# A change to a kernel

A Trainium2 kernel in raw Bass. Each change is traced through the code before it is run; then its result is given, and at the end why.

## The inputs

From the reference program:

~~~python
D_MODEL = 1024
BATCH = 1
SEQ = 512
DEPTH = 2
CHUNK = 64
N_A_LAYERS = DEPTH // 2
N_B_LAYERS = DEPTH - N_A_LAYERS
MLA_HEADS = 8
Q_LORA = 384
KV_LORA = 256
NOPE_DIM = 128
ROPE_DIM = 64
V_DIM = 128
ROPE_THETA = 10000.0
Q_BLOCK = 128
B_HEADS = 16
B_HEAD_DIM = 64
LEFT_CHUNKS = 8
BAND = (LEFT_CHUNKS + 1) * CHUNK
MAX_REL = 256
REL_TABLE = MAX_REL + CHUNK
D_FF = -(-8 * D_MODEL // (3 * 256)) * 256
EPS = 1e-6
DEPTH_2 = 1
N_HEADS = 8
HEAD_DIM = 64
N_KV_GROUPS = 2
HEADS_PER_GROUP = N_HEADS // N_KV_GROUPS
ATTN_WIDTH = N_HEADS * HEAD_DIM
KV_WIDTH = N_KV_GROUPS * HEAD_DIM
CMP_BLOCK = 32
CMP_STRIDE = 16
CMP_HIDDEN = 128
SEL_BLOCK = 64
SEL_TOP = 16
WINDOW = 512
Q_CHUNK = 64
FORCE_BONUS = 1.0e4
NEG_INF = -1.0e30
CONV_CH = 512
CONV_WIDTH = 31
FFN_DIM = 2816
FFN_CONV_WIDTH = 3
NORM_EPS = 1e-6
IN_SIZES = (ATTN_WIDTH, KV_WIDTH, KV_WIDTH, KV_WIDTH, KV_WIDTH, KV_WIDTH, KV_WIDTH,
            3 * N_HEADS, 2 * CONV_CH, 2 * D_MODEL)
N_IN = sum(IN_SIZES)
def setup_inputs(seed=0):
    out = dict(first_inputs(seed))
    for name, value in second_inputs(seed + 1).items():
        if name != "x":
            out[name + "_2"] = value
    return out
def setup_inputs(seed=0):
    import zlib
    import numpy as np
    out = dict(_drawn_inputs(seed))
    spreads = {}
    factors = {'norm1_g_2': 4.783,
     'cmp_pe_k_2': 8.0,
     'cmp_pe_v_2': 7.585,
     'cmp_k_w1_2': 5.377,
     'cmp_k_w2_2': 5.47,
     'conv_dw_b_2': 8.0,
     'conv_ln_g_2': 5.845,
     'conv_ln_b_2': 22.098,
     'norm2_g_2': 2.827,
     'ffn_dw_b_2': 7.447}
    for name, (base, spread) in spreads.items():
        noise = np.random.default_rng([zlib.crc32(name.encode()), seed]).standard_normal(out[name].shape)
        drawn = base * np.exp(spread * noise) if base else spread * noise
        out[name] = __import__('jax').numpy.asarray(drawn.astype(out[name].dtype))
    for name, factor in factors.items():
        out[name] = (out[name] * factor).astype(out[name].dtype)
    return out
~~~

## The kernel

This version passes the check below. Parts that the changes do not touch are left out, as marked.

~~~python
import numpy as np
import concourse.bass as bass
from concourse import mybir
from concourse.alu_op_type import AluOpType as ALU
F32 = mybir.dt.float32
F32R = mybir.dt.float32r
I32 = mybir.dt.int32
ACT = mybir.ActivationFunctionType
AX = mybir.AxisListType
P = 128
T = 512
D = 1024
KD = D // P
FF = 2816
KF = FF // P
QL, KVL = 384, 256
HEADS_A, NOPE, ROPE = 8, 128, 64
PAIRS_B = 8
PAIRS_C = 4
QT = T // P
EPS = 1e-6
# ... lines 22 to 27 left out
HUGE = 3.0e38
# ... lines 29 to 31 left out
    at = 0
# ... lines 33 to 37 left out
def weight_units(w):
    def tile(name, m, ks):
        return [(name, k, [(m * P, (m + 1) * P)]) for k in range(ks)]
    def ffn_units(gate, up, down):
        for j in range(KF):
            yield tile(gate, j, KD)
            yield tile(up, j, KD)
        for half in range(2):
            for kk in range(KF // 2):
# ... lines 47 to 56 stand in the diff
            kn = lambda h: [("mla_ukv", k, [(h * 256, h * 256 + 128)]) for k in range(2)]
            v = lambda h: [("mla_ukv", k, [(h * 256 + 128, h * 256 + 256)]) for k in range(2)]
            qr = [("mla_uq", k, [(h * 192 + 128, h * 192 + 192) for h in (h0, h1)]) for k in range(3)]
            yield q(h0) + q(h1)
            yield qr + kn(h0)
            yield kn(h1) + v(h0) + v(h1)
        for m in range(KD):
            yield tile("mla_o", m, KD)
        yield from ffn_units("gate0", "up0", "down0")
        for p in range(PAIRS_B):
            yield tile("kv", KD + p, KD)
            yield tile("kv", p, KD)
# ... lines 69 to 105 left out
    stream = np.zeros((n, P, KD * P), np.float32)
# ... lines 107 to 109 left out
    return stream
def column_map(items):
    at, where = 0, {}
    for name, n in items:
        where[name] = (at, n)
        at += n
    return where, at
GAINS = [("pre0", 8), ("post0", 8), ("fpre0", 8), ("fpost0", 8), ("gq", 3), ("gkv", 2), ("kvsrc", 8),
         ("pre1", 8), ("post1", 8), ("fpre1", 8), ("fpost1", 8), ("norm1", 8), ("norm2", 8), ("final", 8),
# ... lines 119 to 126 stand in the diff
    def put(name, a):
        at, n = CONST_AT[name]
        c[:, at:at + n] = np.asarray(a, np.float32).reshape(P, n)
    q = np.arange(P)[:, None]
    j = np.arange(T)[None, :]
    put("ident", np.eye(P))
    put("ones", np.ones((P, P)))
    put("eps", np.full(P, EPS))
    put("maskA", np.where((q < CHUNK) & (j >= T - CHUNK), MASKED, 0.0))
    dist = q + (T - P) - j
# ... lines 137 to 147 left out
class Signal:
    def __init__(self, nc, name, unit=1):
        self.sem, self.unit, self.value, self.after, self.known = nc.alloc_semaphore(name), unit, 0, {}, False
    def done(self, *keys):
        self.value += self.unit
        for key in keys:
            self.after[key] = self.value
        return self.sem, self.unit
    def at(self, key):
        return self.sem, self.after[key] if self.known else 1
    def again(self):
        self.value, self.known = 0, True
class Count:
    def wait_ge(self, sem, value):
        return self
    def then_inc(self, sem, value):
        return self
# ... lines 165 to 168 left out
def build(nc, x_in, pos_in, stream, gains_in, consts_in, rel_in, w1_in, out):
    n_units = weight_units(None)[0]
    KB = 1024
    def sb(name, shape, offset, dt=F32):
        return nc.alloc_sbuf_tensor_at(name, shape, dt, offset=offset)
    X = 16512
    HH, HL = X + 16 * KB, X + 32 * KB
    WR = X + 48 * KB
    Y = WR + 24 * KB
# ... lines 178 to 180 left out
    hh = sb("hh", [P, KD, T], HH, F32R)
    hl = sb("hl", [P, KD, T], HL, F32R)
    raw = [sb(f"raw{j}", [P, 1024], WR + 4 * KB * j) for j in range(2)]
# ... lines 184 to 191 left out
    cqh = sb("cqh", [P, 5, T], R2, F32R)
    cql = sb("cql", [P, 5, T], R2 + 10 * KB, F32R)
    krope = sb("krope", [P, T], R2 + 20 * KB)
    cosT = sb("cosT", [P, T], R2 + 22 * KB)
    sinT = sb("sinT", [P, T], R2 + 24 * KB)
    probsA = [sb(f"probsA{j}", [P, 1280], R2 + 26 * KB + 5 * KB * j) for j in range(2)]
    swapA = sb("swapA", [P, T], R2 + 36 * KB)
    maskA = sb("maskA", [P, T], R2 + 38 * KB)
# ... lines 200 to 223 left out
    probsC = [sb("probsC0", [P, 1280], C + 4 * KB), sb("probsC1", [P, 1280], R4)]
    kcz = sb("kcz", [P, 2, 2, 32], C + 14 * KB)
    zpad = [sb(f"zpad{j}", [P, TAPS - 1 + T], (Y, R4)[j]) for j in range(2)]
    zc = sb("zc", [P, 4, T], Y + 4 * KB)
# ... lines 228 to 239 stand in the diff
    vcb = [sb(f"vcb{g}", [64, P], Y + 13 * KB + 512 * g) for g in range(2)]
    hid = [sb(f"hid{j}", [P, 64], C3 + 896 + 256 * j) for j in range(2)]
    rel = sb("rel", [16, 640], Y)
    assert C3 + 896 + 512 <= 229344
    bias_dram = nc.dram_tensor("bias_scratch", (16, P, T), F32, kind="Internal").ap()
    rel_dram = nc.dram_tensor("rel_scratch", (16, 640), F32, kind="Internal").ap()
    bank = [nc.alloc_psum_tensor(f"bank{j}", [P, T], F32) for j in range(8)]
    def cc(name, a=0, n=None):
        o, w = CONST_AT[name]
        return cst[:, o + a:o + a + (w if n is None else n)]
    def gg(name, k=0, n=1):
# ... lines 251 to 258 stand in the diff
    w1_got = [Signal(nc, f"w1_loaded{j}", 16) for j in range(2)]
    out_put = Signal(nc, "out_stored", 16)
    w_hi, w_lo = Signal(nc, "weight_high"), Signal(nc, "weight_low")
    proj, summed = Signal(nc, "projected"), Signal(nc, "summed")
    scored, turned, mixed = Signal(nc, "scored"), Signal(nc, "transposed"), Signal(nc, "mixed")
# ... lines 264 to 273 stand in the diff
    slot, before, last_in = [], [], {}
    for u in range(n_units):
        own = [(n, i) for n in FIRST for i, d in enumerate(((-4, 0), (-3, 1), (3,))) if u - FIRST[n] in d]
        if own:
            j = own[0]
            at = R + KB * OWN_AT[j[0]][j[1]]
            slot.append(slot[last_in[j]] if j in last_in else
                        (sb(f"own_hi{u}", [P, 1024], at, F32R), sb(f"own_lo{u}", [P, 1024], at + 4 * KB, F32R)))
        else:
            j = min((0, 1), key=lambda i: last_in.get(i, -1))
            slot.append((whi[j], wlo[j]))
        before.append(last_in.get(j))
        last_in[j] = u
    def own_slot_free(e, u):
        for n, b in FIRST.items():
            i = {-4: 1, -3: 3, 3: 5}.get(u - b)
            if i is not None and n in ("B", "C"):
                e.wait_ge(*proj.at(("unit", b - 11 + i)))
            elif i is not None and n == "F1":
# ... lines 293 to 301 stand in the diff
        turn["act"] += 1
        if u >= n_units:
            return
        e.wait_ge(*raw_in[u % 2].at(u))
        if before[u] is not None:
            e.wait_ge(*proj.at(("unit", before[u])))
# ... lines 308 to 330 stand in the diff
    ORDER = (0, 2, 1, 3)
    PO = {0: 0, 1: 128, 2: 384, 3: 768}
    GROUPS = ((0, (0, 2)), (1, (1,)), (2, (3,)))
    def W(t):
        return (t + 1) * P
    def pe_scores(e, g, n, pieces):
        b, tiles = GROUPS[g]
        for t in tiles:
            for i, (qf, kf) in enumerate(pieces):
                mm = e.matmul(bank[b][:, SPOT[t][1]:SPOT[t][1] + W(t)], qf[:, t * P:(t + 1) * P], kf[:, 0:W(t)],
                              start=i == 0, stop=i == len(pieces) - 1)
        mm.then_inc(*scored.done((n, g)))
    def dve_min(e, n, t, pb, st, bias, scale):
        b, c = SPOT[t]
        e.tensor_tensor_reduce(out=pb[:, PO[t]:PO[t] + W(t)], in0=bank[b][:, c:c + W(t)], in1=bias[:, T - W(t):T],
                               scale=-scale, scalar=HUGE, op0=ALU.add, op1=ALU.min,
                               accum_out=stat[:, st + t:st + t + 1]).then_inc(*stats.done((n, "min", t)))
    def dve_mins(e, n, pb, st, bias, scale):
        e.wait_ge(*scored.at((n, 0)))
        dve_min(e, n, 0, pb, st, bias, scale)
        dve_min(e, n, 2, pb, st, bias, scale)
        e.wait_ge(*scored.at((n, 1)))
        dve_min(e, n, 1, pb, st, bias, scale)
        e.wait_ge(*scored.at((n, 2)))
        dve_min(e, n, 3, pb, st, bias, scale)
    def act_exp(e, n, pb, st, order=ORDER):
        for t in order:
            r = pb[:, PO[t]:PO[t] + W(t)]
            e.wait_ge(*stats.at((n, "min", t)))
            e.activation(r, r, ACT.Exp, scale=-1.0, bias=stat[:, st + t:st + t + 1],
                         accum_out=stat[:, st + 4 + t:st + 5 + t]).then_inc(*expd.done((n, t)))
    def dve_normalise(e, n, pb, st, gate=None, order=ORDER):
        r = stat[:, st + 8:st + 12]
        e.wait_ge(*expd.at((n, order[-1])))
        e.reciprocal(r, stat[:, st + 4:st + 8]).then_inc(*stats.done((n, "inv")))
        e.wait_ge(*stats.at((n, "inv")))
        if gate is not None:
            e.tensor_tensor(r, r, gate, ALU.mult).then_inc(*stats.done((n, "gated")))
            e.wait_ge(*stats.at((n, "gated")))
        for t in order:
            v = pb[:, PO[t]:PO[t] + W(t)]
            e.tensor_scalar(v, v, stat[:, st + 8 + t:st + 9 + t], None, ALU.mult).then_inc(*normed.done((n, t)))
# ... lines 373 to 386 left out
    def act_spread(e, n, tiles, banks=(5, 6)):
        for t in tiles:
            b = turn_bank("turn_act", banks)
            e.wait_ge(*turned.at((n, t)))
            e.activation(PT[:, 0:t + 1, t * P:(t + 1) * P], bank[b][:, 0:W(t)].rearrange("p (k c) -> p k c", c=P),
                         ACT.Copy).then_inc(*spread.done((n, t)))
# ... lines 393 to 398 left out
    def pe_token_major(e, n, src, banks=(5, 6)):
# ... lines 400 to 407 left out
    def act_token_major(e, n, dst, banks=(5, 6)):
        b = turn_bank("turn_act", banks)
        e.wait_ge(*turned.at(n))
        e.activation(dst[:, :, :], bank[b][:, :].rearrange("p (k c) -> p k c", c=P), ACT.Copy).then_inc(*spread.done(n))
    def dve_scale(e, bk, r, dst, key):
        e.tensor_tensor(dst, bank[bk][:, :], r[:, :], ALU.mult).then_inc(*evicted.done(key))
    def act_square(e, dst, src, key):
        e.activation(dst[:, :], src, ACT.Square).then_inc(*squared.done(key))
    def pe_sum(e, bk, src, first, last, key):
        e.matmul(bank[bk][:, :], ones, src, start=first, stop=last).then_inc(*summed.done(key))
    def dve_mean(e, r, bk, n, key):
        e.wait_ge(*summed.at(key))
        e.tensor_scalar(r[:, :], bank[bk][:, :], 1.0 / n, EPS, ALU.mult, ALU.add).then_inc(*stats.done((key, "mean")))
    def act_root(e, r, key):
        e.wait_ge(*stats.at((key, "mean")))
        e.activation(r[:, :], r[:, :], ACT.Sqrt).then_inc(*made.done((key, "root")))
    def dve_inverse(e, r, key):
        e.wait_ge(*made.at((key, "root")))
        e.reciprocal(r[:, :], r[:, :]).then_inc(*stats.done((key, "inv")))
    def dve_low(e, lo, src, gain, hi, key):
        e.wait_ge(*high.at(key))
        e.scalar_tensor_tensor(lo, src, gain, hi.bitcast(F32), ALU.mult, ALU.subtract).then_inc(*low.done(key))
    TWO_PI = 2 * np.pi
    c1 = float(np.float32(6.28125))
    c2 = float(np.float32(np.round((TWO_PI - c1) * 2 ** 21) / 2 ** 21))
# ... lines 433 to 446 stand in the diff
        elif n in (3, 10):
            op = e.tensor_scalar(kk_[:, :], kk_[:, :], MAGIC, None, ALU.add)
# ... lines 449 to 560 stand in the diff
        for a in range(4):
            b = a ^ 1
            e.activation(swapA[32 * a:32 * a + 32, :], src[32 * b:32 * b + 32, :], ACT.Copy).then_inc(*made.done((key, "swap", a)))
    def rope_dve(e, key, src, dst):
        e.wait_ge(*made.at((key, "swap", 3)))
        e.tensor_tensor(swapA[:, :], swapA[:, :], sinT[:, :], ALU.mult).then_inc(*formed.done((key, "sin")))
        e.tensor_tensor(src[:, :], src[:, :], cosT[:, :], ALU.mult).then_inc(*formed.done((key, "cos")))
        e.wait_ge(*formed.at((key, "cos")))
        e.tensor_tensor(dst[:, :], src[:, :], swapA[:, :], ALU.add).then_inc(*formed.done(key))
    UNIT_A = (("q0", 0, 3, 0), ("q1", 0, 3, 1)), (("qr", 0, 3, 0), ("k0", 3, 2, 1)), (("k1", 3, 2, 0), ("v0", 3, 2, 1), ("v1", 3, 2, 0))
    BEFORE_A = {"q0": "v1", "q1": "v0", "qr": "q0", "k0": "q1", "k1": "qr", "v0": "k0", "v1": "k1"}
    def mla_output_pe(e, u, at, p, which, i):
        name, c0, n, j = UNIT_A[which][i]
# ... lines 574 to 579 stand in the diff
                e.wait_ge(*spread.at((BEFORE_A[name], p - 1)))
        else:
            e.wait_ge(*evicted.at((BEFORE_A[name], p)))
        for k in range(n):
            mm = product(e, u, at + k, bank[5 + j][:, :], cqh[:, c0 + k, :], cql[:, c0 + k, :], k == 0, k == n - 1)
        mm.then_inc(*(proj.done((name, p), ("unit", u)) if i == len(UNIT_A[which]) - 1 else proj.done((name, p))))
        return at + n
    def mla_unit_pe(e, which, p, outputs=(0, 1, 2), u=None, at=0):
        u = next_unit(e) if u is None else u
        for i in outputs:
            if i < len(UNIT_A[which]):
                at = mla_output_pe(e, u, at, p, which, i)
        return u, at
    def mla_values_pe(e, p, i):
        src = (vtmpB, tmp[7])[i]
# ... lines 595 to 605 left out
    def mla_rope_act(e, p):
        e.wait_ge(*evicted.at(("qr", p)))
        e.wait_ge(*formed.at(("rope", p - 1) if p else "rope_k"))
# ... lines 609 to 611 left out
    def mla_evict_dve(e, p, name):
        e.wait_ge(*proj.at((name, p)))
        if name == "q0" and p >= 2:
            e.wait_ge(*scored.at((("A", p - 2), 1, 3)))
# ... lines 616 to 621 left out
    def mla_scores_pe(e, p):
        b = p % 2
        e.wait_ge(*formed.at(("rope", p)))
        for part, rotary in enumerate((((0, 0), (1, 0), (0, 2), (1, 2)), ((0, 1), (1, 1), (0, 3), (1, 3)))):
# ... lines 626 to 636 left out
            for h, t in sorted(rotary, key=lambda ht: (ht[1] == 3, ht)):
                bk, c = SPOT_A[h, t]
                e.matmul(bank[bk][:, c:c + W(t)], qn[b][h][:, t * P:(t + 1) * P], kn[b][h][:, 0:W(t)],
                         start=False, stop=True, skip_group_check=True).then_inc(*scored.done((("A", p), h, t)))
    def mla_mins_dve(e, p):
        if p:
            e.wait_ge(*turned.at((("A", p - 1), 1, 2)))
        else:
            e.wait_ge(*mask_got.at(0))
        for h, t in ((0, 0), (0, 2), (1, 0), (1, 2), (0, 1), (1, 1), (0, 3), (1, 3)):
# ... lines 647 to 650 left out
            e.wait_ge(*scored.at((("A", p), h, t if t else 2)))
            e.tensor_tensor_reduce(out=pb[:, PO[t]:PO[t] + W(t)], in0=bank[bk][:, c:c + W(t)], in1=maskA[:, T - W(t):T],
                                   scale=-SCALE_A, scalar=HUGE, op0=ALU.add, op1=ALU.min,
                                   accum_out=stat[:, st + t:st + t + 1]).then_inc(*stats.done(((("A", p), h), "min", t)))
    def mla_exp_act(e, p):
        for h in range(2):
            if p:
                e.wait_ge(*stats.at(((("A", p - 1), h), "inv")))
        for h, t in ((0, 0), (0, 2), (1, 0), (1, 2), (0, 1), (1, 1), (0, 3), (1, 3)):
            st, r = 16 * h, probsA[h][:, PO[t]:PO[t] + W(t)]
            e.wait_ge(*stats.at(((("A", p), h), "min", t)))
            e.activation(r, r, ACT.Exp, scale=-1.0, bias=stat[:, st + t:st + t + 1],
                         accum_out=stat[:, st + 4 + t:st + 5 + t]).then_inc(*expd.done(((("A", p), h), t)))
    def mla_transposes_pe(e, p, h):
        if h == 0:
            e.wait_ge(*stats.at(((("A", p), 1), "min", 3)))
        for i, parts in enumerate(TURNED):
            if (h, i) == (1, 2):
                e.wait_ge(*spread.at((("A", p), 0, 2)))
            for k, c in parts:
                bk = (2 * h, 2 * h + 1, 4)[i]
                for t in range(k, QT):
                    e.wait_ge(*normed.at(((("A", p), h), t)))
                    mm = e.transpose(bank[bk][:, c + (t - k) * P:c + (t - k + 1) * P],
                                     probsA[h][:, PO[t] + k * P:PO[t] + (k + 1) * P], ident)
            mm.then_inc(*turned.done((("A", p), h, i)))
    def mla_spread_act(e, p, h):
        for i, (at, w) in enumerate(((0, 512), (512, 512), (1024, 256))):
            e.wait_ge(*turned.at((("A", p), h, i)))
            e.activation(PTB[h][:, at:at + w], bank[(2 * h, 2 * h + 1, 4)[i]][:, 0:w], ACT.Copy)\
                .then_inc(*spread.done((("A", p), h, i)))
    MIXED_IN = (7, 1)
    def mla_times_v_pe(e, p, h):
# ... lines 684 to 690 stand in the diff
        mm.then_inc(*mixed.done(("A", p, h)))
    def mla_out_act(e, p, h):
        e.wait_ge(*mixed.at(("A", p, h)))
        e.activation(oh[:, 2 * p + h, :], bank[MIXED_IN[h]][:, :], ACT.Copy).then_inc(*high.done(("A", p, h)))
    def mla_out_dve(e, p, h):
        e.wait_ge(*high.at(("A", p, h)))
# ... lines 697 to 704 stand in the diff
            more = p + 1 < NA
            mla_scores_pe(e, p)
            if more:
                mla_unit_pe(e, 0, p + 1)
                mla_unit_pe(e, 1, p + 1)
            mla_transposes_pe(e, p, 0)
            if more:
                u, at = mla_unit_pe(e, 2, p + 1, (0,))
            mla_transposes_pe(e, p, 1)
            if more:
                mla_unit_pe(e, 2, p + 1, (1, 2), u, at)
            mla_times_v_pe(e, p, 0)
            if more:
                mla_values_pe(e, p + 1, 0)
# ... lines 719 to 730 stand in the diff
        shifted = bass.AP(tensor=rel_dram.tensor, offset=P - 1, ap=[[640, 16], [-1, P], [1, T]])
        e.dma_start(bias_dram, shifted).then_inc(*bias_put.done(0))
        for p in range(NA):
            more = p + 1 < NA
# ... lines 735 to 739 left out
            if more:
                mla_rope_act(e, p + 1)
                round_unit(e)
            mla_spread_act(e, p, 0)
            mla_spread_act(e, p, 1)
            if more:
                round_unit(e)
            mla_out_act(e, p, 0)
            if more:
# ... lines 749 to 763 stand in the diff
            mla_evict_dve(e, 0, name)
        for p in range(NA):
            more = p + 1 < NA
# ... lines 767 to 783 left out
        for _ in range(n):
            e.matmul(bank[bk][:, 0:P], ones, ident, start=True, stop=True)
    def token_sums_pe(e, bk, src, first, last):
        for t in range(QT):
            mm = e.matmul(bank[bk][:, t:t + 1], src[:, t * P:(t + 1) * P], ones[:, 0:1], start=first and t == 0,
                          stop=last and t == QT - 1, skip_group_check=True)
        return mm
    def spread_tokens_pe(e, bk, key, col):
        e.wait_ge(*stats.at((key, "tokens")))
        for t in range(QT):
            mm = e.matmul(bank[bk][:, t * P:(t + 1) * P], stat[:, col + t:col + t + 1].to_broadcast([P, P]), ident,
                          start=True, stop=True)
        mm.then_inc(*summed.done((key, "inverse")))
    def add_square(e, key, m, through):
        e.wait_ge(*squared.at((key, m)))
        if m > 1:
            e.wait_ge(*formed.at((key, "sq", m - 1)))
        e.tensor_tensor(tmp[7][:, :], tmp[7][:, :], through[m % len(through)][:, :], ALU.add).then_inc(*formed.done((key, "sq", m)))
    def square_tile(e, key, m, src, through):
        if m > len(through):
            e.wait_ge(*formed.at((key, "sq", m - len(through))))
        act_square(e, through[m % len(through)] if m else tmp[7], src, (key, m))
    def token_root_pe(e, key, spare, sums):
        fill_clock(e, 2, spare)
        e.wait_ge(*formed.at((key, "sq", KD - 2)))
# ... lines 809 to 887 left out
    def join_act(e, key, gain, through, second=None, both=True):
# ... lines 889 to 895 left out
    def join_root_act(e, key, both=True):
# ... lines 897 to 910 left out
    def join_dve(e, key, before, post, gain, through, second=None):
# ... lines 912 to 963 left out
    def ffn_act(e, key, conv):
        for j in range(KF):
            if j >= (1 if conv else 3):
                round_unit(e)
            if conv:
                for r, part in enumerate(("gate", "up")):
# ... lines 970 to 974 left out
                    e.activation(bank[4 + r][:, :], tmp[2 + r][:, :], ACT.Identity, scale=gg("fdw", (r * KF + j) * 3 + 2),
                                 bias=gg("fdwb", r * KF + j)).then_inc(*made.done((key, part, j)))
# ... lines 977 to 1026 left out
            e.tensor_tensor(u[:, :], (bank[5] if conv else u)[:, :], g[:, :], ALU.mult).then_inc(*formed.done((key, "product", j)))
            e.wait_ge(*formed.at((key, "product", j)))
            e.tensor_scalar(fh[:, j, :], u[:, :], 1.0, None, ALU.mult).then_inc(*formed.done((key, "high", j)))
# ... lines 1030 to 1058 left out
    def pair_mins_dve(e, n, h, pb, bias, scale, order=ORDER):
        st = 16 * h
        for t in order:
            bk, c = PAIR_SPOT[h, t]
            e.wait_ge(*scored.at((n, h, bk)))
            e.tensor_tensor_reduce(out=pb[:, PO[t]:PO[t] + W(t)], in0=bank[bk][:, c:c + W(t)], in1=bias[:, T - W(t):T],
                                   scale=-scale, scalar=HUGE, op0=ALU.add, op1=ALU.min,
# ... lines 1066 to 1350 left out
            e.tensor_scalar(bank[6][:, :], zp[:, 0:T], gg("dw", c * TAPS), gg("dwb", c), ALU.mult, ALU.add)\
                .then_inc(*formed.done(("tap", c, 0)))
            e.tensor_scalar(bank[7][:, :], zp[:, 1:1 + T], gg("dw", c * TAPS + 1), None, ALU.mult)\
# ... lines 1354 to 1386 left out
            e.tensor_tensor(zc[:, c, :], zc[:, c, :], rs[2][:, :], ALU.mult).then_inc(*formed.done(("unit", c)))
# ... lines 1388 to 1533 left out
            e.tensor_scalar(biasC[h][:, :], cc("dist"), -8.0 * SLOPES[2 * p + h], None, ALU.mult).then_inc(*formed.done(("biasC", p, h)))
# ... lines 1535 to 1586 left out
    def merge_pe(e):
# ... lines 1588 to 1614 left out
        token_sums_pe(e, 6, tmp[7], True, True).then_inc(*summed.done(("x2", KD - 1)))
        project_and_root_pe(e, 3, hh, hl, ("F2", "up", 0), "x2")
    def merge_act(e):
        for m in range(KD):
            round_unit(e)
            e.wait_ge(*formed.at(("merge", m)))
            e.activation(mh[:, m, :], tmp[2 + m % 2][:, :], ACT.Copy).then_inc(*high.done(("merge", m)))
        root_table_act(e, "x2")
        for m in range(KD):
            round_unit(e)
            e.wait_ge(*joined.at(("x2", m)))
            e.activation(hh[:, m, :], x[:, m, :], ACT.Copy, scale=gg("norm2", m)).then_inc(*high.done(("x2", m)))
            square_tile(e, "x2", m, x[:, m, :], bank[4:6])
        join_root_act(e, "x2", False)
    def merge_dve(e):
        for m in range(KD):
            ba, bb, ta, tb = 2 * (m % 2), 2 * (m % 2) + 1, 2 + m % 2, 4 + m % 2
            e.wait_ge(*proj.at(("attn_br", m)))
            if m in (0, 4):
                e.wait_ge(*made.at(("gate", 11 + m)))
            e.tensor_tensor(tmp[ta][:, :], bank[ba][:, :], gsig[:, m, :], ALU.mult).then_inc(*evicted.done(("attn_br", m)))
            e.tensor_tensor(tmp[tb][:, :], bank[bb][:, :], gsig[:, 8 + m, :], ALU.mult).then_inc(*evicted.done(("conv_br", m)))
            e.wait_ge(*evicted.at(("conv_br", m)))
            e.tensor_tensor(tmp[ta][:, :], tmp[ta][:, :], tmp[tb][:, :], ALU.add).then_inc(*formed.done(("merge", m)))
            e.wait_ge(*high.at(("merge", m)))
            e.tensor_tensor(ml[:, m, :], tmp[ta][:, :], mh[:, m, :].bitcast(F32), ALU.subtract).then_inc(*low.done(("merge", m)))
        for m in range(KD):
            e.wait_ge(*proj.at(("x", m)))
            e.tensor_tensor(x[:, m, :], bank[m % 2][:, :], x[:, m, :], ALU.add).then_inc(*joined.done(("x2", m)))
# ... lines 1644 to 1649 left out
    def final_dve(e):
        e.wait_ge(*summed.at((("F2", "down"), "inverse")))
        for k in range(KD):
            e.scalar_tensor_tensor(y[:, k, :], x[:, k, :], gg("final", k), bank[7][:, :], ALU.mult, ALU.mult)\
                .then_inc(*joined.done(("out", k)))
    def final_act(e):
        for k in range(KD):
            e.wait_ge(*joined.at(("out", k)))
            e.dma_start(out_v[:, k, :], y[:, k, :]).then_inc(*out_put.done(k))
# ... lines 1659 to 1668 stand in the diff
    def tensor_program(e):
        latents_pe(e)
        mla_pe(e)
        out_pe(e, "oA")
# ... lines 1673 to 1713 left out
        turn.update(pe=0, act=0, turn_pe=0, turn_act=0)
# ... lines 1715 to 1723 left out
    with block:
        @block.sync
        def _(e):
            sync_program(e)
        @block.gpsimd
        def _(e):
            gpsimd_program(e)
        @block.tensor
        def _(e):
            tensor_program(e)
        @block.scalar
        def _(e):
            scalar_program(e)
        @block.vector
        def _(e):
            vector_program(e)
def kernel(**inputs):
# ... lines 1741 to 1753 left out
    stream = weight_units(weights)
# ... lines 1755 to 1780 left out
~~~

## The check

Each version is built for the chip and then run in the instruction-level simulator with its race detector on. The run must end, and the outputs must be finite and agree with the reference within bounds. A version can fail by a data race, a semaphore race, a deadlock, NaN or inf, wrong values, a read of memory that it has not written, or a refusal by the build. The simulator fills memory that was never written with NaN and refuses most reads of bytes that still belong to an earlier tile.

## Change 1, to the kernel above

~~~diff
--- before.py
+++ after.py
@@ -47,10 +47,10 @@
                 yield [(down, 2 * kk + r, [((4 * half + m) * P, (4 * half + m + 1) * P)])
                        for r in range(2) for m in range(4)]
     def plan():
+        kr = (QL + KVL, QL + KVL + ROPE)
+        yield [("mla_a", k, [kr, kr]) for k in range(KD)]
         for m in range(5):
             yield tile("mla_a", m, KD)
-        kr = (QL + KVL, QL + KVL + ROPE)
-        yield [("mla_a", k, [kr, kr]) for k in range(KD)]
         for p in range(HEADS_A // 2):
             h0, h1 = 2 * p, 2 * p + 1
             q = lambda h: [("mla_uq", k, [(h * 192, h * 192 + 128)]) for k in range(3)]
@@ -119,8 +119,8 @@
          ("dw", 4 * TAPS), ("dwb", 4), ("lng", 4), ("lnb", 4), ("fdw", 2 * KF * 3), ("fdwb", 2 * KF),
          ("pek", 16), ("pev", 16), ("w2k", P), ("w2v", 64)]
 GAIN_AT, N_GAIN = column_map(GAINS)
-CONSTS = [("ident", P), ("ones", P), ("cdist", 4 * 32), ("cmask", 4 * 32), ("cvalid", 4 * 32), ("inv", 1),
-          ("sgn", 1), ("eps", 1), ("dist", T), ("maskA", T)]
+CONSTS = [("inv", 1), ("sgn", 1), ("eps", 1), ("pad", 1), ("ones", P), ("ident", P), ("cdist", 4 * 32),
+          ("cmask", 4 * 32), ("cvalid", 4 * 32), ("dist", T), ("maskA", T)]
 CONST_AT, N_CONST = column_map(CONSTS)
 def shape_constants():
     c = np.zeros((P, N_CONST), np.float32)
@@ -228,12 +228,13 @@
     tmp = [sb(f"tmp{j}", [P, T], C + 2 * KB * j) for j in range(8)]
     rs = [sb(f"rs{j}", [P, T], C + 16 * KB + 2 * KB * ((j + 2) % 3)) for j in range(3)]
     C2 = C + 22 * KB
-    n_fixed = CONST_AT["maskA"][0]
+    n_fixed, n_early = CONST_AT["maskA"][0], CONST_AT["cdist"][0]
+    g_early = GAIN_AT["dw"][0]
     cst = sb("cst", [P, n_fixed], C2)
     gn = sb("gn", [P, N_GAIN], C2 + ((n_fixed * 4 + 31) // 32) * 32)
     C3 = C2 + ((n_fixed * 4 + 31) // 32) * 32 + ((N_GAIN * 4 + 31) // 32) * 32
     pos_i = sb("positions", [P, T], Y + 8 * KB, I32)
-    rope_tmp = [sb(f"rope_tmp{j}", [P, T], Y + 10 * KB + 2 * KB * j) for j in range(3)]
+    rope_tmp = [sb(f"rope_tmp{j}", [P, T], Y + (10, 12, 14, 4)[j] * KB) for j in range(4)]
     stat = sb("stat", [P, 64], C3)
     gtok = sb("gtok", [P, QT, 24], C3 + 256)
     pC = sb("pC", [P, QT, 64], Y + 12 * KB)
@@ -251,8 +252,9 @@
         return gn[:, GAIN_AT[name][0] + k:GAIN_AT[name][0] + k + n]
     ident, ones = cc("ident"), cc("ones")
     raw_in = [Signal(nc, f"raw_loaded{j}", 16) for j in range(2)]
-    x_got = [Signal(nc, f"x_loaded{j}", 16) for j in range(2)]
+    x_got = [Signal(nc, f"x_loaded{j}", 16) for j in range(5)]
     gains_got, consts_got = Signal(nc, "gains_loaded", 16), Signal(nc, "consts_loaded", 16)
+    later_gains_got, later_consts_got = Signal(nc, "later_gains_loaded", 16), Signal(nc, "later_consts_loaded", 16)
     pos_got, mask_got = Signal(nc, "positions_loaded", 16), Signal(nc, "mask_loaded", 16)
     rel_got, rel_put, bias_put = Signal(nc, "rel_loaded", 16), Signal(nc, "rel_stored", 16), Signal(nc, "bias_stored", 16)
     bias_got = [Signal(nc, f"bias_loaded{j}", 16) for j in range(2)]
@@ -264,10 +266,12 @@
     high, squared, expd = Signal(nc, "high_part"), Signal(nc, "squared"), Signal(nc, "exponent")
     spread, made = Signal(nc, "transposed_copied"), Signal(nc, "function_applied")
     evicted, low, stats = Signal(nc, "evicted"), Signal(nc, "low_part"), Signal(nc, "statistic")
+    first_low = Signal(nc, "first_weight_low")
     normed, joined, formed = Signal(nc, "normalised"), Signal(nc, "joined"), Signal(nc, "vector_formed")
     every = raw_in + x_got + bias_got + w1_got + [
-        gains_got, consts_got, pos_got, mask_got, rel_got, rel_put, bias_put, out_put, w_hi, w_lo, proj, summed, scored,
+        gains_got, consts_got, later_gains_got, later_consts_got, first_low, pos_got, mask_got, rel_got, rel_put, bias_put, out_put, w_hi, w_lo, proj, summed, scored,
         turned, mixed, high, squared, expd, spread, made, evicted, low, stats, normed, joined, formed]
+    X_PIECES = (0, 1, 2, 4, 6)
     turn = {}
     FIRST = {"F0": 26, "B": 92, "F1": 124, "C": 190}
     OWN_AT = {"F0": (72, 80, 64), "B": (0, 8, 16), "F1": (48, 56, 36), "C": (0, 8, 16)}
@@ -293,9 +297,16 @@
                 e.wait_ge(*proj.at(("qB", PAIRS_B - 1)))
             elif i == 5:
                 e.wait_ge(*high.at(("A", NA - 1, 1)))
+    def low_done(e, u):
+        e.wait_ge(*(first_low if u < 2 else w_lo).at(u))
     def load_units(e):
         for u in range(2, n_units):
-            e.wait_ge(*w_lo.at(u - 2))
+            low_done(e, u - 2)
+            if u == 4:
+                e.dma_start(maskA[:, :], consts_in[:, n_fixed:n_fixed + T]).then_inc(*mask_got.done(0))
+                e.dma_start(rel[:, 255:575], rel_in).then_inc(*rel_got.done(0))
+                e.dma_start(cst[:, n_early:n_fixed], consts_in[:, n_early:n_fixed]).then_inc(*later_consts_got.done(0))
+                e.dma_start(gn[:, g_early:], gains_in[:, g_early:]).then_inc(*later_gains_got.done(0))
             e.dma_start(raw[u % 2][:, :], stream[u, :, :]).then_inc(*raw_in[u % 2].done(u))
     def round_unit(e):
         u = turn["act"]
@@ -308,23 +319,29 @@
         own_slot_free(e, u)
         e.activation(slot[u][0][:, :], raw[u % 2][:, :], ACT.Copy).then_inc(*w_hi.done(u))
     def low_units(e):
-        for u in range(n_units):
+        for u in range(2, n_units):
             e.wait_ge(*w_hi.at(u))
             e.tensor_tensor(slot[u][1][:, :], raw[u % 2][:, :], slot[u][0][:, :].bitcast(F32), ALU.subtract)\
                 .then_inc(*w_lo.done(u))
+    def first_low_dve(e, u):
+        e.wait_ge(*w_hi.at(u))
+        e.tensor_tensor(slot[u][1][:, :], raw[u % 2][:, :], slot[u][0][:, :].bitcast(F32), ALU.subtract)\
+            .then_inc(*first_low.done(u))
     def next_unit(e):
         u = turn["pe"]
         turn["pe"] += 1
-        e.wait_ge(*w_lo.at(u))
+        low_done(e, u)
         return u
     def product(e, u, blk, o, h, l, first, last):
         wh, wl = (w[:, blk * P:(blk + 1) * P] for w in slot[u])
         e.matmul(o, wh, h, start=first, stop=False)
         e.matmul(o, wh, l, start=False, stop=False)
         return e.matmul(o, wl, h, start=False, stop=last)
-    def project(e, bk, hb, lb, key, ks=KD):
+    def project(e, bk, hb, lb, key, ks=KD, between={}):
         u = next_unit(e)
         for k in range(ks):
+            if k in between:
+                between[k]()
             mm = product(e, u, k, bank[bk][:, :], hb[:, k, :], lb[:, k, :], k == 0, k == ks - 1)
         mm.then_inc(*proj.done(key, ("unit", u)))
     SPOT = {0: (0, 0), 2: (0, 128), 1: (1, 0), 3: (2, 0)}
@@ -433,14 +450,15 @@
     c3 = float(np.float32(TWO_PI - c1 - c2))
     MAGIC = 1.5 * 2.0 ** 23
     PI32 = 3.1415925
-    ang, kk_, rr = rope_tmp
+    ang, kk_, rr, rr_cos = rope_tmp
     def dve_table(e, n):
-        if n:
-            e.wait_ge(*(made.at("sin") if n == 9 else made.at("cos") if n == 16 else formed.at(("table", n - 1))))
         if n == 0:
             e.wait_ge(*pos_got.at(0))
             op = e.tensor_copy(ang[:, :], pos_i[:, :])
-        elif n == 1:
+        else:
+            e.wait_ge(*formed.at(("table", n - 1)))
+            r = rr if n < 9 else rr_cos
+        if n == 1:
             op = e.tensor_scalar(ang[:, :], ang[:, :], cc("inv"), None, ALU.mult)
         elif n in (2, 9):
             op = e.tensor_scalar(kk_[:, :], ang[:, :], float(1.0 / TWO_PI), 0.0 if n == 2 else 0.25, ALU.mult, ALU.add)
@@ -449,112 +467,169 @@
         elif n in (4, 11):
             op = e.tensor_scalar(kk_[:, :], kk_[:, :], -MAGIC, None, ALU.add)
         elif n in (5, 12):
-            op = e.scalar_tensor_tensor(rr[:, :], kk_[:, :], -c1, ang[:, :], ALU.mult, ALU.add)
+            op = e.scalar_tensor_tensor(r[:, :], kk_[:, :], -c1, ang[:, :], ALU.mult, ALU.add)
         elif n in (6, 13):
-            op = e.scalar_tensor_tensor(rr[:, :], kk_[:, :], -c2, rr[:, :], ALU.mult, ALU.add)
+            op = e.scalar_tensor_tensor(r[:, :], kk_[:, :], -c2, r[:, :], ALU.mult, ALU.add)
         elif n in (7, 14):
-            op = e.scalar_tensor_tensor(rr[:, :], kk_[:, :], -c3, rr[:, :], ALU.mult, ALU.add)
+            op = e.scalar_tensor_tensor(r[:, :], kk_[:, :], -c3, r[:, :], ALU.mult, ALU.add)
         elif n == 8:
-            op = e.tensor_scalar(rr[:, :], rr[:, :], PI32, -PI32, ALU.min, ALU.max)
+            op = e.tensor_scalar(r[:, :], r[:, :], PI32, -PI32, ALU.min, ALU.max)
         elif n == 15:
-            e.tensor_scalar(rr[:, :], rr[:, :], float(np.pi / 2), None, ALU.add).then_inc(*formed.done("quarter"))
+            e.tensor_scalar(r[:, :], r[:, :], float(np.pi / 2), None, ALU.add).then_inc(*formed.done("quarter"))
             e.wait_ge(*formed.at("quarter"))
-            op = e.tensor_scalar(rr[:, :], rr[:, :], PI32, -PI32, ALU.min, ALU.max)
-        elif n == 16:
-            op = e.tensor_scalar(sinT[:, :], sinT[:, :], cc("sgn"), None, ALU.mult)
+            op = e.tensor_scalar(r[:, :], r[:, :], PI32, -PI32, ALU.min, ALU.max)
         op.then_inc(*formed.done(("table", n)))
+    LAT = {0: "q", 1: "q", 2: "q", 3: "kv", 4: "kv"}
+    R_AT = {"x": 32, "q": 36, "kv": 40}
+    R_BANK = {"x": 4, "q": 0, "kv": 1}
+    SQ_INTO = {0: tmp[1], 1: bank[6], 2: bank[7], 3: tmp[2], 4: tmp[5]}
+    def latent_sums_pe(e, name, parts):
+        for i, (wait, src) in enumerate(parts):
+            e.wait_ge(*wait)
+            mm = token_sums_pe(e, R_BANK[name], src, i == 0, i == len(parts) - 1)
+        mm.then_inc(*summed.done((name, "tokens")))
     def latents_pe(e):
+        e.wait_ge(*formed.at("warm"))
+        for _ in range(16):
+            e.matmul(bank[4][:, 0:P], tmp[3][:, 0:P], tmp[3][:, 0:P], start=True, stop=True)
         u = next_unit(e)
-        for k in range(KD):
-            e.wait_ge(*low.at(("pre0", k)))
-            mm = product(e, u, k, bank[0][:, :], hh[:, k, :], hl[:, k, :], k == 0, k == KD - 1)
-            if k == KD - 1:
-                mm.then_inc(*proj.done(("a", 0), ("unit", u)))
-            e.wait_ge(*squared.at(("x", k)))
-            pe_sum(e, 7, tmp[k % 2][:, :], k == 0, k == KD - 1, ("x", k))
-        for m in range(1, 5):
-            if m >= 3:
-                e.wait_ge(*evicted.at(("a", m - 3)))
-            project(e, m % 3, hh, hl, ("a", m))
-            e.wait_ge(*squared.at(("a", m - 1)))
-            if m == 4:
-                e.wait_ge(*stats.at((("x", 7), "mean")))
-            pe_sum(e, 6 if m < 4 else 7, tmp[(m - 1) % 2][:, :], m in (1, 4), m == 3, ("a", m - 1))
-        e.wait_ge(*evicted.at(("a", 3)))
-        project(e, 0, hh, hl, "kr")
-        e.wait_ge(*squared.at(("a", 4)))
-        pe_sum(e, 7, tmp[0][:, :], False, True, ("a", 4))
+        for k in range(KD + 1):
+            if k < KD:
+                e.wait_ge(*high.at(("pre0", k)))
+                e.matmul(bank[5][:, :], slot[u][0][:, k * P:(k + 1) * P], hh[:, k, :], start=k == 0, stop=False)
+                e.matmul(bank[5][:, :], slot[u][1][:, k * P:(k + 1) * P], hh[:, k, :], start=False, stop=False)
+            if k:
+                e.wait_ge(*low.at(("pre0", k - 1)))
+                mm = e.matmul(bank[5][:, :], slot[u][0][:, (k - 1) * P:k * P], hl[:, k - 1, :], start=False, stop=k == KD)
+        mm.then_inc(*proj.done("kr", ("unit", u)))
+        project(e, 0, hh, hl, ("a", 0))
+        project(e, 1, hh, hl, ("a", 1), between={
+            2: lambda: latent_sums_pe(e, "x", ((formed.at(("x", "sq", KD - 2)), tmp[7]), (squared.at(("x", KD - 1)), tmp[0]))),
+            6: lambda: spread_tokens_pe(e, 4, "x", 32)})
+        project(e, 2, hh, hl, ("a", 2))
+        project(e, 3, hh, hl, ("a", 3))
+        e.wait_ge(*made.at(("x", "inv")))
+        project(e, 4, hh, hl, ("a", 4), between={
+            1: lambda: latent_sums_pe(e, "q", ((formed.at(("lat", "sq", 2)), tmp[1]),)),
+            6: lambda: spread_tokens_pe(e, 0, "q", 36)})
+    def latent_root_act(e, name):
+        if name == "x":
+            e.wait_ge(*summed.at(("x", "tokens")))
+            e.activation(stat[:, 32:36], bank[4][:, 0:QT], ACT.Sqrt, scale=1.0 / D, bias=cc("eps")).then_inc(*made.done(("x", "root")))
+        else:
+            c = R_AT[name]
+            e.wait_ge(*stats.at((name, "mean")))
+            e.activation(stat[:, c:c + 4], stat[:, c:c + 4], ACT.Sqrt).then_inc(*made.done((name, "root")))
+    def latent_inverse_act(e, name):
+        e.wait_ge(*summed.at((name, "inverse")))
+        e.activation(rs[("x", "q", "kv").index(name)][:, :], bank[R_BANK[name]][:, :], ACT.Copy).then_inc(*made.done((name, "inv")))
+    def latent_act(e, m):
+        g = gg("gq", m) if m < 3 else gg("gkv", m - 3)
+        e.wait_ge(*proj.at(("a", m)))
+        e.activation(cqh[:, m, :], bank[m][:, :], ACT.Copy, scale=g).then_inc(*high.done(("a", m)))
+        if m == 1:
+            e.wait_ge(*formed.at(("x", "sq", 6)))
+        act_square(e, SQ_INTO[m], bank[m][:, :], ("a", m))
     def latents_act(e):
-        e.dma_start(gn[:, :], gains_in).then_inc(*gains_got.done(0))
-        e.dma_start(cst[:, :], consts_in[:, 0:n_fixed]).then_inc(*consts_got.done(0))
+        e.dma_start(gn[:, 0:g_early], gains_in[:, 0:g_early]).then_inc(*gains_got.done(0))
+        e.dma_start(cst[:, 0:n_early], consts_in[:, 0:n_early]).then_inc(*consts_got.done(0))
         e.dma_start(pos_i[:, :], pos_in.to_broadcast([P, T])).then_inc(*pos_got.done(0))
-        e.dma_start(maskA[:, :], consts_in[:, n_fixed:n_fixed + T]).then_inc(*mask_got.done(0))
-        e.dma_start(rel[:, 255:575], rel_in).then_inc(*rel_got.done(0))
         round_unit(e)
         e.wait_ge(*gains_got.at(0))
         e.wait_ge(*consts_got.at(0))
         for k in range(KD):
             if k == 4:
                 round_unit(e)
-            if k % 4 == 0:
-                e.wait_ge(*x_got[k // 4].at(0))
+            if k in X_PIECES:
+                e.wait_ge(*x_got[X_PIECES.index(k)].at(0))
             e.activation(hh[:, k, :], x[:, k, :], ACT.Copy, scale=gg("pre0", k)).then_inc(*high.done(("pre0", k)))
-            if k >= 2:
-                e.wait_ge(*summed.at(("x", k - 2)))
-            act_square(e, tmp[k % 2], x[:, k, :], ("x", k))
-            if k == 4:
-                e.wait_ge(*formed.at(("table", 8)))
-                e.activation(sinT[:, :], rr[:, :], ACT.Sin).then_inc(*made.done("sin"))
-        act_root(e, rs[0], ("x", 7))
+        for k in range(KD):
+            if k == 2:
+                round_unit(e)
+            if k == KD - 1:
+                act_square(e, tmp[0], x[:, k, :], ("x", k))
+            else:
+                square_tile(e, "x", k, x[:, k, :], bank[6:8])
         round_unit(e)
-        for m in range(5):
-            if m:
-                round_unit(e)
-            if m == 3:
-                act_root(e, rs[1], ("a", 2))
-            e.wait_ge(*evicted.at(("a", m)))
-            g = gg("gq", m) if m < 3 else gg("gkv", m - 3)
-            e.activation(cqh[:, m, :], tmp[2 + m % 4][:, :], ACT.Copy, scale=g).then_inc(*high.done(("a", m)))
-            if m >= 2:
-                e.wait_ge(*summed.at(("a", m - 2)))
-            else:
-                e.wait_ge(*summed.at(("x", 6 + m)))
-            act_square(e, tmp[m % 2], tmp[2 + m % 4][:, :], ("a", m))
-            if m == 0:
-                e.wait_ge(*formed.at(("table", 15)))
-                e.activation(cosT[:, :], rr[:, :], ACT.Sin).then_inc(*made.done("cos"))
+        latent_act(e, 0)
+        latent_root_act(e, "x")
+        latent_inverse_act(e, "x")
+        round_unit(e)
+        latent_act(e, 1)
+        e.wait_ge(*formed.at(("table", 8)))
+        e.activation(sinT[:, :], rr[:, :], ACT.Sin).then_inc(*made.done("sin"))
+        e.wait_ge(*formed.at(("table", 15)))
+        e.activation(cosT[:, :], rr_cos[:, :], ACT.Sin).then_inc(*made.done("cos"))
+        round_unit(e)
+        latent_act(e, 2)
+        e.wait_ge(*evicted.at("kr"))
+        rope_act(e, "rope_k", tmp[6])
+        round_unit(e)
+        latent_root_act(e, "q")
+        latent_act(e, 3)
+        latent_inverse_act(e, "q")
         e.wait_ge(*formed.at("rel_ends"))
         e.dma_start(rel_dram, rel[:, :]).then_inc(*rel_put.done(0))
-        round_unit(e)
+    def latent_low_dve(e, m):
+        e.wait_ge(*high.at(("a", m)))
+        e.scalar_tensor_tensor(cql[:, m, :], bank[m][:, :], gg("gq", m) if m < 3 else gg("gkv", m - 3),
+                               cqh[:, m, :].bitcast(F32), ALU.mult, ALU.subtract).then_inc(*low.done(("a", m)))
+    def latent_square_dve(e, m):
+        e.wait_ge(*squared.at(("a", m)))
+        if m == 2:
+            e.wait_ge(*formed.at(("lat", "sq", 1)))
+        e.tensor_tensor(tmp[1][:, :], tmp[1][:, :], SQ_INTO[m][:, :], ALU.add).then_inc(*formed.done(("lat", "sq", m)))
+    def latent_mean_dve(e, name, n):
+        c = R_AT[name]
+        e.wait_ge(*summed.at((name, "tokens")))
+        e.scalar_tensor_tensor(stat[:, c:c + 4], bank[R_BANK[name]][:, 0:QT], 1.0 / n, stat[:, 44:48], ALU.mult, ALU.add)\
+            .then_inc(*stats.done((name, "mean")))
+    def latent_inverse_dve(e, name):
+        c = R_AT[name]
+        e.wait_ge(*made.at((name, "root")))
+        e.reciprocal(stat[:, c:c + 4], stat[:, c:c + 4]).then_inc(*stats.done((name, "tokens")))
     def latents_dve(e):
+        e.memset(tmp[3][:, 0:P], 0.0).then_inc(*formed.done("warm"))
+        first_low_dve(e, 0)
         e.wait_ge(*gains_got.at(0))
         e.wait_ge(*consts_got.at(0))
-        tables = iter(range(17))
         for k in range(KD):
+            if k == 4:
+                first_low_dve(e, 1)
             dve_low(e, hl[:, k, :], x[:, k, :], gg("pre0", k), hh[:, k, :], ("pre0", k))
-            if k < 7:
+        tables = iter(range(16))
+        for k in range(1, KD - 1):
+            add_square(e, "x", k, bank[6:8])
+            dve_table(e, next(tables))
+            if k > 3:
                 dve_table(e, next(tables))
-                dve_table(e, next(tables))
-        dve_mean(e, rs[0], 7, D, ("x", 7))
-        dve_table(e, next(tables))
-        dve_inverse(e, rs[0], ("x", 7))
-        e.wait_ge(*stats.at((("x", 7), "inv")))
-        for m in range(5):
-            if m == 3:
-                dve_mean(e, rs[1], 6, QL, ("a", 2))
-                dve_inverse(e, rs[1], ("a", 2))
-            e.wait_ge(*proj.at(("a", m)))
-            if m == 4:
-                e.wait_ge(*squared.at(("a", 0)))
-            dve_scale(e, m % 3, rs[0], tmp[2 + m % 4][:, :], ("a", m))
-            dve_low(e, cql[:, m, :], tmp[2 + m % 4][:, :], gg("gq", m) if m < 3 else gg("gkv", m - 3), cqh[:, m, :], ("a", m))
-            if m < 2:
-                dve_table(e, next(tables))
+        latent_low_dve(e, 0)
+        e.wait_ge(*summed.at(("x", "tokens")))
+        e.tensor_scalar(stat[:, 44:48], bank[4][:, 0:QT], EPS / D, EPS * EPS, ALU.mult, ALU.add).then_inc(*stats.done("eps"))
+        latent_inverse_dve(e, "x")
+        for _ in range(4):
+            dve_table(e, next(tables))
+        e.wait_ge(*made.at(("x", "inv")))
+        dve_scale(e, 5, rs[0], tmp[6][:, :], "kr")
+        latent_low_dve(e, 1)
+        latent_square_dve(e, 1)
+        for n in tables:
+            dve_table(e, n)
         e.wait_ge(*rel_got.at(0))
         e.tensor_scalar(rel[:, 255:575], rel[:, 255:575], float(CHUNK) ** 0.5, None, ALU.mult).then_inc(*formed.done("rel"))
         e.wait_ge(*formed.at("rel"))
         e.tensor_copy(rel[:, 0:255], rel[:, 255:256].to_broadcast([16, 255])).then_inc(*formed.done("rel_far"))
         e.tensor_copy(rel[:, 575:640], rel[:, 574:575].to_broadcast([16, 65])).then_inc(*formed.done("rel_ends"))
+        latent_low_dve(e, 2)
+        latent_square_dve(e, 2)
+        e.wait_ge(*made.at("sin"))
+        e.tensor_scalar(sinT[:, :], sinT[:, :], cc("sgn"), None, ALU.mult).then_inc(*formed.done("signed"))
+        e.wait_ge(*made.at("cos"))
+        e.wait_ge(*formed.at("signed"))
+        latent_mean_dve(e, "q", QL)
+        rope_dve(e, "rope_k", tmp[6], krope)
+        latent_inverse_dve(e, "q")
+        latent_low_dve(e, 3)
     SCALE_A = float(NOPE + ROPE) ** -0.5
     NA = HEADS_A // 2
     def rope_act(e, key, src):
@@ -574,6 +649,9 @@
         if name == "q1" and p:
             e.wait_ge(*stats.at(((("A", p - 1), 1), "min", 1)))
         if (name, p) == ("q0", 0):
+            e.wait_ge(*evicted.at("kr"))
+            e.wait_ge(*low.at(("a", 2)))
+        if (name, p) == ("k0", 0):
             e.wait_ge(*low.at(("a", 4)))
         if BEFORE_A[name] in ("v0", "v1"):
             if p:
@@ -684,7 +762,6 @@
         e.wait_ge(*spread.at((("A", p), h, 2)))
         if p == 0:
             e.wait_ge(*spread.at(("v1", 0)))
-            e.wait_ge(*stats.at((("a", 4), "mean")))
         for k in range(QT):
             mm = e.matmul(bank[MIXED_IN[h]][:, k * P:T], vA[p % 2][h][:, k, :], PTB[h][:, PT_AT[k]:PT_AT[k] + T - k * P],
                           start=k == 0, stop=k == QT - 1)
@@ -697,8 +774,14 @@
         e.tensor_tensor(ol[:, 2 * p + h, :], bank[MIXED_IN[h]][:, :], oh[:, 2 * p + h, :].bitcast(F32), ALU.subtract)\
             .then_inc(*low.done(("A", p, h)))
     def mla_pe(e):
-        for which in range(3):
-            mla_unit_pe(e, which, 0)
+        e.wait_ge(*later_gains_got.at(0))
+        mla_unit_pe(e, 0, 0)
+        e.wait_ge(*made.at(("q", "inv")))
+        latent_sums_pe(e, "kv", ((squared.at(("a", 3)), tmp[2]), (squared.at(("a", 4)), tmp[5])))
+        u, at = mla_unit_pe(e, 1, 0, (0,))
+        spread_tokens_pe(e, 1, "kv", 40)
+        mla_unit_pe(e, 1, 0, (1,), u, at)
+        mla_unit_pe(e, 2, 0)
         mla_values_pe(e, 0, 0)
         mla_values_pe(e, 0, 1)
         for p in range(NA):
@@ -719,12 +802,15 @@
                 mla_values_pe(e, p + 1, 1)
             mla_times_v_pe(e, p, 1)
     def mla_act(e):
-        e.wait_ge(*evicted.at("kr"))
-        rope_act(e, "rope_k", tmp[6])
         round_unit(e)
-        act_root(e, rs[2], ("a", 4))
+        latent_act(e, 4)
+        latent_root_act(e, "kv")
         round_unit(e)
+        latent_inverse_act(e, "kv")
+        e.activation(stat[:, 28:29], cc("eps"), ACT.Exp).then_inc(*made.done("exp_table"))
         mla_rope_act(e, 0)
+        round_unit(e)
+        e.wait_ge(*later_gains_got.at(0))
         round_unit(e)
         mla_values_act(e, 0)
         e.wait_ge(*rel_put.at(0))
@@ -749,15 +835,16 @@
                 mla_values_act(e, p + 1)
         mla_out_act(e, NA - 1, 1)
     def mla_dve(e):
-        e.wait_ge(*proj.at("kr"))
-        dve_scale(e, 0, rs[0], tmp[6][:, :], "kr")
-        rope_dve(e, "rope_k", tmp[6], krope)
+        e.wait_ge(*made.at(("q", "inv")))
         mla_evict_dve(e, 0, "q0")
+        latent_low_dve(e, 4)
+        latent_mean_dve(e, "kv", KVL)
         mla_evict_dve(e, 0, "q1")
-        dve_mean(e, rs[2], 7, KVL, ("a", 4))
-        dve_inverse(e, rs[2], ("a", 4))
-        e.wait_ge(*stats.at((("a", 4), "inv")))
+        latent_inverse_dve(e, "kv")
+        e.wait_ge(*later_gains_got.at(0))
+        e.wait_ge(*later_consts_got.at(0))
         mla_evict_dve(e, 0, "qr")
+        e.wait_ge(*made.at(("kv", "inv")))
         mla_evict_dve(e, 0, "k0")
         rope_dve(e, ("rope", 0), tmp[6], qr[0])
         for name in ("k1", "v0", "v1"):
@@ -1659,10 +1746,12 @@
         e.wait_ge(*out_put.at(KD - 1))
     def sync_program(e):
         x_v = x_in.rearrange("(k p) t -> p k t", p=P)
-        e.dma_start(x[:, 0:4, :], x_v[:, 0:4, :]).then_inc(*x_got[0].done(0))
         e.dma_start(raw[0][:, :], stream[0, :, :]).then_inc(*raw_in[0].done(0))
-        e.dma_start(x[:, 4:8, :], x_v[:, 4:8, :]).then_inc(*x_got[1].done(0))
-        e.dma_start(raw[1][:, :], stream[1, :, :]).then_inc(*raw_in[1].done(1))
+        for i, k in enumerate(X_PIECES):
+            if i == 3:
+                e.dma_start(raw[1][:, :], stream[1, :, :]).then_inc(*raw_in[1].done(1))
+            last = (X_PIECES + (KD,))[i + 1]
+            e.dma_start(x[:, k:last, :], x_v[:, k:last, :]).then_inc(*x_got[i].done(0))
         load_units(e)
     def gpsimd_program(e):
         low_units(e)
~~~

### Trace

1. Hunks in order.
- plan: the `kr` unit becomes unit 0; `mla_a` tiles become units 1..5.
- CONSTS reordered with a `pad` column. `n_early` and `g_early` split the two constant loads. A fourth `rope_tmp` sits at Y+4 KB.
- Five `x_got`, two `later_*` signals, and `first_low`, incremented by the vector queue for units 0 and 1.
- `load_units` takes over the mask, rel and later loads. `low_units` starts at 2. `project` gains `between`.
- Tables use `rr_cos`; n=16 is dropped.
- Latents rewritten: banks 0..4 for a0..a4, 5 for kr, 6/7 for squares; stat 32..47.
- mla: kv statistics interleaved, removed `("a",4)` mean wait, new waits, new ACT unit order, sync x pieces.

2. Constants. The new offsets are inv 0, sgn 1, eps 2, pad 3, ones 4, ident 132, cdist 260, dist 644, maskA 1156. The old `n_fixed` was 1155, or 4620 bytes padded to 4640; the new is 4624, also padded to 4640. `gn` does not move. The early load covers columns 0..259, so inv, sgn, eps, ones and ident arrive under `consts_got`. PE reaches ones and ident only after waits on vector results, and vector waited on `consts_got`. Closed.

3. Could a w_lo wait on unit 0 or 1 remain? `low_done` selects `first_low if u < 2 else w_lo`, in both `next_unit` and `load_units`. Each signal keeps one incrementing engine: first_low on vector, w_lo on gpsimd. No wait can be met by a foreign increment.

4. ACT's unit count. latents_act rounds u0 at start, u1 at k=4, u2 in the square loop, u3, u4 after the x inverse, u5 after Sin, u6 after rope_k. mla_act rounds u7, u8, u9, u10. The old order was 8 plus 3, so 11 both times. With two slots alternating, u2 waits for unit 0 (kr), u4 for unit 2 (a1), u6 for unit 4 (a3), u7 for unit 5 (a4).

5. Deadlock over the x statistic. kr on PE needs high and low of all eight x tiles; vector's `first_low_dve(e, 1)` at k=4 needs u1, rounded by ACT at its own k=4. ACT then squares; k=3 waits for sq 1, which vector forms after its low loop, so this advances. ACT does latent_act(0), then waits for x tokens. PE issues those inside a1 at k=2, needing u2 (already rounded), sq 6 and squared 7. Vector reaches sq 6 with tables 0..6 between; `pos_got` is a plain load. Vector's inverse waits for ACT's root, PE spreads at k=6, and ACT copies to rs[0]. No cycle.

6. Deadlock over q. Vector scales kr after `made x inv`, does low 1 and square 1, runs tables 13..15, then waits on `rel_got`. That load goes out at sync u=4 after w_lo of 2, which gpsimd supplies. a2 needs u3 and a4 needs u5; Sin waits for table 15, which comes first. PE's a4 at k=1 waits for lat sq 2, and vector's q mean follows. ACT's q root comes after rope_k's swaps and u6, which waits for a3. Vector's rope_dve waits for those swaps. PE's spread at k=6 follows the inverse. Closed.

7. Deadlock over kv. PE does q0, q1 (u6), waits for `made q inv`, then for squared a4: ACT rounds u7 after a4 and squares it. Vector takes q0, low 4, the kv mean, q1, the kv inverse. PE's qr waits for evicted q0 and `low_done` of u7; the spread waits for kv tokens; k0 waits for low a4 and q1. ACT rounds u8 before waiting on the kv inverse. No cycle.

8. Bank reuse. Bank 4 holds warm-up, x sums, spread, then a4; `e.wait_ge(*made.at(("x", "inv")))` stands before a4. Bank 5 goes from kr to q0 after evicted kr. Bank 0 gets q sums after lat sq 2, which on vector lies behind low a0, with squared a2 behind squared a0. Bank 1 gets kv sums after low a2 and made q inv. Bank 6: latent_act(1) waits for sq 6 before ACT overwrites, and q1's write comes after PE saw lat sq 2. Bank 7's next square comes later still on ACT. The removed ("a",4) mean wait guarded bank 7, which kv no longer uses.

9. Does kr's vector read of bank 5 lack a `proj kr` wait? It waits for made x inv, which comes after PE's later summed increment; the Trainium skill's TensorE page says matmuls complete in program order. Closed.

10. Same-engine read on vector: stat[44:48] is written with `stats.done("eps")` and read in the q mean, with no direct wait. The later wait on made x inv runs through PE's wait on stats (x, tokens), a higher value of that semaphore, so eps has completed. `signed` is waited before rope_dve. Tables wait on n-1, and `r` is rr below 9, rr_cos from 9, so ACT's Sin on rr meets no overwrite.

11. Two readers of one bank: ACT's root and vector's eps both wake on x tokens and read bank 4; `act_square` of bank m may overlap `latent_low_dve`. The Trainium skill's PSUM page says two engines reading one bank × quadrant at once collide, reads included. Both are reads, so no data depends on their order; whether this simulator flags read against read is not shown. This stays a possible fault.

12. Values. stat 44..47 becomes EPS·(mean+EPS). Adding it to mean(a²) gives the norm of the unscaled latent, so rs[1] and rs[2] absorb x's scale and cqh may hold raw a·g. kr still takes rs[0]. Sums cover tmp[7] (k=0..6) plus tmp[0] (k=7); q sums a0..a2 in tmp[1]; kv sums tmp[2] and tmp[5]. rs[1] is ready before q0, rs[2] before k0. The eviction lines are left out, but the old cqh also lacked its latent norm, so it was applied later.

13. First writes and legality. Warm matmuls read tmp[3][:, 0:P] after the memset's increment. rr_cos (Y+4..6 KB) clears rel (2560 bytes), pos_i and the other three `rope_tmp`. stat 28 lies outside 0..27. Each vector op has one PSUM tensor input. Later gains and consts are waited by vector; PE and ACT wait for gains. Gpsimd does not use them.

14. The waits close, the algebra holds, no cycle appears. The riskiest new access is the shared reading of bank 4 and banks a0..a4 by ACT and vector: a collision by the chip's rule, but reads only. For writers, `made x inv` before a4 closes bank 4. The forecast is a pass, with a bank conflict as the main alternative.

Verdict before the run: it passes the check (chance of passing: 70 in 100).

### Result

The version failed with a data race.

~~~text
PsumBankConflict: PSUM bank conflict (core 0): DVE READ(bank0) and the earlier Activation READ(bank0) both use PSUM bank 0, partitions 0-31, and nothing orders them: the earlier instruction is Activation instruction #25 and engine DVE is only synchronized with Activation instructions through #24.
Prior Instruction I-11432 : ACT Activation out=[dt.float32@tmp1_125_set:[[512, 128], [1, 512]]] in=[dt.float32@bank0_set:[[512, 128], [1, 512]], 0, 1, 0] func=ActivationFunctionType.Square  update:S[squared]++1
Current Instruction I-13847 : DVE TensorScalarPtr wait:S[high_part]>=9 out=[dt.float32r@cql_64_set:[[2560, 128], [1, 512]]] in=[dt.float32@bank0_set:[[512, 128], [1, 512]], dt.float32@gn_136_set+32:[[637, 128], [1, 1]], dt.float32@cqh_63_set:[[2560, 128], [1, 512]]] op0=AluOpType.mult reverse0=False op1=AluOpType.subtract reverse1=False apply_transpose=False is_tensor_scalar_addr=False is_scalar_tensor_tensor=True is_tensor_tensor_scan=False negate_second_output=False  update:S[low_part]++1
~~~

## Trying a fix

Step 11 found this fault: DVE I-13847 is `latent_low_dve(e, 0)`, waiting only `high_part>=9`; Activation #25, I-11432, is `act_square` of bank 0. DVE must wait for `squared`. The same step's bank 4 pair, the eps product beside ACT's root, needs `made` root.

~~~diff
--- before.py
+++ after.py
@@ -573,4 +573,5 @@
     def latent_low_dve(e, m):
         e.wait_ge(*high.at(("a", m)))
+        e.wait_ge(*squared.at(("a", m)))
         e.scalar_tensor_tensor(cql[:, m, :], bank[m][:, :], gg("gq", m) if m < 3 else gg("gkv", m - 3),
                                cqh[:, m, :].bitcast(F32), ALU.mult, ALU.subtract).then_inc(*low.done(("a", m)))
@@ -606,4 +607,5 @@
         latent_low_dve(e, 0)
         e.wait_ge(*summed.at(("x", "tokens")))
+        e.wait_ge(*made.at(("x", "root")))
         e.tensor_scalar(stat[:, 44:48], bank[4][:, 0:QT], EPS / D, EPS * EPS, ALU.mult, ALU.add).then_inc(*stats.done("eps"))
         latent_inverse_dve(e, "x")
~~~

All five low parts now follow ACT's last read of their bank, and the eps product follows the root's read of bank 4. No cycle appears: the square of a1 needs only sq 6, which vector forms earlier, and the root needs only PE's sums. No increment moves, so the counts stay. The remaining risk is a second fault in the left-out eviction or load lines; a pass is likelier. Chance of passing: 80 in 100.

The patched version passed the check.

The pass confirms the two waits together; neither was run alone, the bank 4 pair was never reported, and the patched version was not run on a chip. It cures the fault: each low part now follows the Square, and the eps product follows the root. In `latent_act` the Square could wait for `low` instead, an order that was not run. "ACT's last read of their bank" holds only for the reads of the latent: `latent_inverse_act` reads banks 0 and 1 again later. "needs only sq 6" is false: `latent_act(e, 1)` also waits for `proj.at(("a", m))`. The low part's wait on `high` already covered that wait, so the finding of no cycle stands.

## Why change 1 failed

The rule is on the Trainium skill's PSUM page: two engines on one bank and quadrant at once collide, reads included. Before the change VectorE alone read the latent banks, through `dve_scale` into `tmp`, and ACT's Copy and Square read `tmp`; `dve_mean` likewise left ACT's root an SBUF tile. On a chip the page gives error 1004 and mostly wrong data for colliding readers.

The trace in hindsight. Step 11 found both pairs, cited the right rule and kept them as a possible fault, but played the rule down: "Both are reads, so no data depends on their order; whether this simulator flags read against read is not shown." The cited page says colliding readers mostly get wrong data, so two reads that overlap do harm. The printed `e.wait_ge(*high.at(("a", m)))`, against the Square that ACT runs after the Copy that signals `high`, was enough to forecast a failure. Step 14 repeats the error with "but reads only".

Step 8 cleared banks for write-after-read reuse but did not test concurrent readers.

The bank 4 pair, which step 11 also named, is ordered in the patched version, where VectorE waits for ACT's root before it reads the sums. The run that failed stopped at bank 0 and did not report that pair.

To carry over. When a change makes ScalarE and VectorE both read a PSUM bank directly, check that waits, direct or in a chain, order each pair of such reads of one bank and quadrant, since two reads collide as a read and a write do.
